# A change to a kernel

A Trainium2 kernel in Tile. Each change is traced through the code before it is run; then its result is given, and at the end why.

## The inputs

From the reference program:

~~~python
D_MODEL = 1024
BATCH = 1
SEQ = 1024
DEPTH = 1
DEC_BATCH = 8
DEC_SEQ = 4
PAST_LEN = 8192
PAGE_SIZE = 128
GM_WIDTH = D_MODEL
GM_GROUPS = 4
GM_CHUNK = 128
ML_HEADS = 4
ML_HEAD_DIM = D_MODEL // ML_HEADS
ML_WIDTH = ML_HEADS * ML_HEAD_DIM
ML_CHUNK = 64
CONV_W = 4
D_FF = -(-8 * D_MODEL // (3 * 256)) * 256
EPS = 1e-6
IN_SPLITS = (GM_WIDTH, GM_WIDTH, ML_WIDTH, ML_WIDTH, ML_WIDTH, ML_WIDTH, ML_HEADS, ML_HEADS, D_MODEL, D_MODEL)
IN_COLS = sum(IN_SPLITS)
kernel_name = "gated_gmlp_mlstm_hybrid_step"
_first_inputs = setup_inputs
_narrow_inputs = setup_inputs
~~~

The reference program's inputs, by name, type and shape:

~~~text
x_prompt: float32 [1, 1024, 1024]
x_sample: float32 [8, 4, 1024]
state_conv: float32 [1, 8, 3, 2048]
state_C: float32 [1, 8, 4, 256, 256]
state_n: float32 [1, 8, 4, 256]
state_m: float32 [1, 8, 4]
g_norm1: float32 [1, 1024]
w_in: float32 [1, 1024, 8200]
b_i: float32 [1, 4]
b_f: float32 [1, 4]
ln_g: float32 [1, 1024]
ln_b: float32 [1, 1024]
w_s: float32 [1, 4, 128, 128]
b_s: float32 [1, 4, 128]
conv_w: float32 [1, 4, 2048]
conv_b: float32 [1, 2048]
hn_g: float32 [1, 1024]
b_gate: float32 [1, 2, 1024]
w_proj_a: float32 [1, 1024, 1024]
w_proj_b: float32 [1, 1024, 1024]
w_out: float32 [1, 1024, 1024]
g_norm2: float32 [1, 1024]
w_ffn_in: float32 [1, 1024, 5632]
w_ffn_out: float32 [1, 2816, 1024]
g_final: float32 [1024]
~~~

## The kernel

This version passes the check below. Parts that the changes do not touch are left out, as marked.

~~~python
from collections import deque
from contextlib import ExitStack, nullcontext
import concourse.bass as bass
import concourse.tile as tile
from concourse import mybir
from concourse._compat import with_exitstack
from concourse.masks import make_identity
F32 = mybir.dt.float32
F32R = mybir.dt.float32r
AF = mybir.ActivationFunctionType
ALU = mybir.AluOpType
P = 128
D = 1024
TP = 1024
TS = 32
T = TP + TS
KT = D // P
H = 4
DH = 256
CW = 352
NB = 8
LT = 4
DFF = 2816
NF = DFF // P
# ... lines 25 to 27 left out
NCST = 4
# ... lines 29 to 33 left out
HT = T // 2
HC = HT // 2
# ... lines 36 to 46 left out
):
    nc = tc.nc
    PE, V, A, G, SP = nc.tensor, nc.vector, nc.scalar, nc.gpsimd, nc.sync
    sp = ctx.enter_context(tc.tile_pool(name="slots", bufs=SLOTS))
    wp = ctx.enter_context(tc.tile_pool(name="wp", bufs=2))
    cp = ctx.enter_context(tc.tile_pool(name="cp", bufs=1))
    mp = ctx.enter_context(tc.tile_pool(name="mp", bufs=2))
    scoped = ctx.enter_context(ExitStack())
    lp = scoped.enter_context(tc.tile_pool(name="lp", bufs=2))
# ... lines 56 to 60 left out
    dp = ctx.enter_context(tc.tile_pool(name="dp", bufs=1, space=bass.MemoryType.DRAM))
# ... lines 62 to 65 left out
    def f(ap):
        return ap.bitcast(F32)
# ... lines 68 to 71 left out
    act_d = dp.tile([NF, P, T], F32, name="act_d")
# ... lines 73 to 85 left out
    decB = lp.tile([P, 64], F32, bufs=1, name="decB")
# ... lines 87 to 100 left out
        for _ in range(n):
# ... lines 102 to 110 left out
    def mm(out, l, r, start, stop, more=False):
        PE.matmul(out, l, r, start=start, stop=stop, skip_group_check=more)
    def tr(out, in_):
        n = in_.shape[0]
        p0 = in_.start_partition if hasattr(in_, "start_partition") else 0
        PE.transpose(out, in_, idn[:n, :n])
    def rstd_cols(ss, n, name, scale=1.0 / D):
# ... lines 118 to 133 left out
    class TJob(Job):
        def __init__(self, src, kt, opnd, evac, ticks=1):
# ... lines 136 to 138 left out
        def prep(self, i, raw):
            kt = self.kt
# ... lines 141 to 144 left out
        def run(self):
            acc = pa.tile([P, 3, 512], F32, tag="acc", name="acc")
            for k in range(self.kt):
                hi, lo = self.opnd[k]
                for c in range(3):
                    cs = slice(c * CW, (c + 1) * CW)
                    mm(acc[:, c, :CW], self.wh[:, k], hi[:, cs], k == 0, False)
                    mm(acc[:, c, :CW], self.wh[:, k], lo[:, cs], False, False)
                for c in range(3):
                    cs = slice(c * CW, (c + 1) * CW)
# ... lines 155 to 159 left out
    def token_mm(o, t, opnd, job, k):
        hi, lo = opnd[k]
# ... lines 162 to 176 left out
    class AJob(Job):
# ... lines 178 to 186 left out
        def half(self, i, q, r):
            ms = slice(P * i, P * (i + 1))
            A.activation(self.hi[q][:, :, ms], r, AF.Copy)
            V.tensor_tensor(self.lo[q][:, :, ms], r, f(self.hi[q][:, :, ms]), op=ALU.subtract)
        def prep(self, i, raw):
            if self.hi is None:
                self.alloc()
            for q in range(2):
                self.half(i, q, raw[:, 4 * q:4 * q + 4])
            if i == 1 and self.gates:
                g = graw
                for q in range(2):
                    V.tensor_copy(self.hi[q][:, :, 256:264], g[:, 4 * q:4 * q + 4])
                    V.tensor_tensor(self.lo[q][:, :, 256:264], g[:, 4 * q:4 * q + 4],
                                    f(self.hi[q][:, :, 256:264]), op=ALU.subtract)
        def run(self):
            n = self.n
            for g in range(3):
                acc = pa.tile([P, 3, 512], F32, tag="acc", name="acc_a")
# ... lines 206 to 215 left out
            if self.after:
                self.after()
    class VStart(Job):
# ... lines 219 to 222 left out
        def prep(self, i, raw):
            self.qs[i // 2].prep(i % 2, raw)
        def run(self):
            vs = [new_v(h) for h in range(2)]
            accs = {}
            for t, q in [(t, q) for t in range(9) for q in range(2)]:
# ... lines 229 to 232 left out
                    accs[t] = pa.tile([P, 3, 512], F32, tag="acc", name="acc_v")
# ... lines 234 to 240 left out
                if q == 1 and t == 8:
                    for i in range(2):
                        r = fold(acc[:, i], self.qs[i].n)
                        G.tensor_copy(vs[i][2][:TS, 2, 0:256], r[:, 0:256])
                    V.tensor_copy(gat[:TS, t, :], r[:, 256:264])
                elif q == 1:
                    for i in range(2):
                        anchor.append(A.activation(vs[i][t // 3][:m, t % 3, 0:256], acc[:m, i, 0:256], AF.Copy,
                                                   scale=sc).ins)
# ... lines 250 to 253 left out
    def add(job):
        jobs.append(job)
        for i, (src, j) in enumerate(job.parts):
            parts.append((src, job, i))
        job_end.append(len(parts))
    def load_to(n):
        while state["loaded"] < min(n, len(parts)):
            i = state["loaded"]
            src, job, _ = parts[i]
            raw = wp.tile([P, KT, P], F32, tag="wh" if i == 3 else "raw", bufs=2 if i == 3 else 3, name="raw")
            if len(src.shape) == 4:
                n = src.shape[1] * src.shape[2]
                SP.dma_start(raw[:, :n].rearrange("p (b k) m -> p b k m", b=src.shape[1]), src)
            else:
                SP.dma_start(raw[:, :src.shape[1]], src)
            raws[i] = raw
            state["loaded"] += 1
    def prep_to(n):
        while state["prepped"] < min(n, len(parts)):
            i = state["prepped"]
            load_to(i + 1)
            _, job, j = parts[i]
# ... lines 276 to 278 left out
    def run_all(upto=None):
        upto = len(jobs) if upto is None else upto
        while state["run"] < upto:
            i = state["run"]
            n = i + 1
            while n < len(jobs) - 1 and not jobs[n].parts:
# ... lines 285 to 289 left out
    def setup_consts():
        V.memset(ones, 1.0)
        warm = mp.tile([P, 1], F32, tag="ss", name="warm")
# ... lines 293 to 296 left out
    def setup_masks():
        G.memset(maskneg, 0.0)
        G.affine_select(out=maskneg, in_=maskneg, pattern=[[1, P]], compare_op=ALU.is_ge,
                        fill=NEG, base=0, channel_multiplier=-1)
        G.memset(masks_s, 0.0)
        G.affine_select(out=masks_s, in_=masks_s, pattern=[[1, TS]], compare_op=ALU.is_ge,
                        fill=NEG, base=0, channel_multiplier=-1)
        m3 = masks_s.rearrange("p (b t) -> p b t", t=LT)
        G.affine_select(out=m3, in_=m3, pattern=[[-LT, NB], [0, LT]], compare_op=ALU.is_ge,
                        fill=NEG, base=0, channel_multiplier=1)
        G.memset(bsel, 0.0)
        b1 = bsel[:, :NB]
        G.memset(b1, 1.0)
        G.affine_select(out=b1, in_=b1, pattern=[[-LT, NB]], compare_op=ALU.is_ge,
                        fill=0.0, base=0, channel_multiplier=1)
        G.affine_select(out=b1, in_=b1, pattern=[[LT, NB]], compare_op=ALU.is_ge,
                        fill=0.0, base=LT - 1, channel_multiplier=-1)
        for q in range(4):
            G.tensor_copy(bm4[TS * q:TS * (q + 1), :], b1)
# ... lines 316 to 326 left out
    def norm_x(grp):
        w = len(grp)
        cols_n = sum(P if t < 8 else TS for t in grp)
        ss = mp.tile([P, 2], F32, tag="ss", name="ss")
        if grp[-1] == 8:
            V.memset(ss, 1.0)
        for i, t in enumerate(grp):
            n = P if t < 8 else TS
            sq = lp.tile([P, D], mybir.dt.bfloat16, tag="cst", bufs=NCST, name="sq")
            with tc.issue_after(anchor[-1]) if anchor else nullcontext():
                A.activation(sq[:n], xt.pop(t)[:n], AF.Square, accum_out=ss[:n, i:i + 1])
        return rstd_cols(ss[:, :w], P, f"n1_{grp[0]}")
    def spread(grp, r):
        rb = bank("rb_ps")
        for i, t in enumerate(grp):
            n = P if t < 8 else TS
            rw = lp.tile([P, P], F32, tag="sT", name="rw")
            V.tensor_copy(rw[:n], r[:n, i:i + 1].to_broadcast([n, P]))
            mm(rb[:, P * i:P * i + n], rw[:n], idn[:n, :n], True, True)
        return rb
    def raw_split(t, k):
        hi, lo = (a[:, P * t:P * (t + 1)] for a in hT[k])
        x = xc[t][k]
        A.activation(hi, x, AF.Copy, scale=g1c(k))
        V.scalar_tensor_tensor(lo, x, g1c(k), f(hi), op0=ALU.mult, op1=ALU.subtract)
    def split_x(grp, rb, k0, k1):
        c0 = P * grp[0]
        for k in range(k0, k1):
            hi, lo = hT[k]
            for i, t in enumerate(grp):
# ... lines 357 to 359 left out
                a = A.activation(hi[:, c0 + P * i:c0 + P * i + n], x, AF.Copy).ins
                if t > 1:
                    anchor.append(a)
                V.tensor_tensor(lo[:, c0 + P * i:c0 + P * i + n], x, f(hi[:, c0 + P * i:c0 + P * i + n]),
                                op=ALU.subtract)
                if t == 8:
                    G.tensor_copy(hi[:, T:T + TS], f(lo[:, TP:T]))
    vtiles = {}
    def new_v(h):
        vs = [S(f"v{h}_{g}")[:, :774].rearrange("p (j n) -> p j n", n=258) for g in range(3)]
        for g in range(3):
            G.memset(vs[g][:, :, 256:258], 1.0)
        vtiles[h] = vs
        return vs
    def v_evac(h):
        def ev(g, acc):
            vs = vtiles[h] if h in vtiles else new_v(h)
            n = 2 if g == 2 else 3
            A.activation(vs[g][:, 0:n, 0:256], acc[:, 0:n, 0:256], AF.Copy)
            if g == 2:
                G.tensor_copy(vs[g][:TS, 2, 0:256], fold(acc[:, 2], 256)[:, 0:256])
        return ev
    def conv_evac(kind, h, dt, dst):
        ct = 8 * kind + 2 * h + dt
        def ev(acc):
            raw = S("raw_qk")
            rs = raw[:, 1027:1083].rearrange("p (b s) -> p b s", s=7)
            G.memset(raw[:, 0:3], 0.0)
            G.tensor_copy(rs[:, :, 0:3],
                          scT[:, 24 * ct:24 * (ct + 1)].rearrange("p (b r) -> p b r", r=3))
            A.activation(raw[:, 3:707].rearrange("p (a c) -> p a c", c=CW), acc[:, 0:2, :CW], AF.Copy)
# ... lines 391 to 411 stand in the diff
        def ev(acc):
            so = S("so")
            A.activation(so[:, :T].rearrange("p (a c) -> p a c", c=CW), acc[:, :, :CW], AF.Sigmoid)
            dst[dt] = so
        return ev
    def sig_evac(i, k):
        def ev(acc):
            s = S("sig")
            A.activation(s[:, :T].rearrange("p (a c) -> p a c", c=CW), acc[:, :, :CW], AF.Sigmoid,
                         bias=bgc(i, k))
            SP.dma_start(sig_d[i][k], s[:, :T])
        return ev
    def gates():
        bc = [P, 9, 4]
        W = 36
        gs = S("gates")
        def v3(t):
            return t.rearrange("p (j h) -> p j h", h=4)
        fp, ax, e, z, z2, acc = (gs[:, W * i:W * (i + 1)] for i in range(6))
# ... lines 431 to 434 left out
        A.activation(e, ax, AF.Exp, scale=-1.0)
        V.tensor_scalar(z, e, 2.0, None, op0=ALU.add)
        V.reciprocal(z, z)
        V.tensor_tensor(z, e, z, op=ALU.mult)
        V.tensor_tensor(z2, z, z, op=ALU.mult)
# ... lines 440 to 442 left out
        V.scalar_tensor_tensor(acc, acc, 1.0, z, op0=ALU.add, op1=ALU.mult)
        V.tensor_scalar(fp, fp, 0.0, None, op0=ALU.min)
# ... lines 445 to 448 left out
        tr(ps[:W, 0:P], lg[:, 0, :])
        tr(ps[:W, P:2 * P], lg[:, 1, :])
# ... lines 451 to 457 left out
        V.memset(R0[32:W].rearrange("p (b t) -> p b t", t=LT)[:, 0:NB, 0:1], 0.0)
        V.memset(RA[32:W].rearrange("p (b t) -> p b t", t=LT)[:, 0:NB, 0:1], NEG)
        V.tensor_tensor_scan(b_[:W], R0[:W], ps[:W, 0:P], 0.0, op0=ALU.mult, op1=ALU.add)
        V.memset(b_[32:W, TS:], 0.0)
        V.tensor_tensor(g_[:W], ps[:W, P:2 * P], b_[:W], op=ALU.subtract)
# ... lines 463 to 466 left out
        tr(ps[0:1, 0:32], a_[:32, P - 1:P])
        tr(ps[0:1, 32:64], b_[:32, P - 1:P])
# ... lines 469 to 481 left out
        tr(ps[:32, 0:1], mrow[:, 0:32])
# ... lines 483 to 486 left out
        def grp(r):
            return r[32:W, 0:TS].rearrange("p (b t) -> p b t", t=LT)
        V.tensor_copy(grp(Min), stm[32:W].to_broadcast([4, NB, LT]))
# ... lines 490 to 492 left out
        V.tensor_copy(grp(ML), grp(M)[:, :, LT - 1:LT].to_broadcast([4, NB, LT]))
        V.tensor_tensor(t0[:W], g_[:W], ML[:W], op=ALU.subtract)
        V.tensor_tensor(t1[:W], b_[:W], M[:W], op=ALU.add)
        SP.dma_start(m_sample, grp(t1)[:, :, LT - 1], allow_slow_non_contiguous=True)
        V.tensor_tensor(t2[:W], Min[:W], M[:W], op=ALU.subtract)
        V.tensor_scalar(nM[:W], M[:W], -1.0, None, op0=ALU.mult)
        V.tensor_tensor(dcy[:W], Min[:W], ML[:W], op=ALU.subtract)
# ... lines 500 to 506 left out
        SP.dma_start(decB, dec_d.unsqueeze(0).to_broadcast([P, 64]))
# ... lines 508 to 511 left out
        for i, r in enumerate((g_, t0, t1, t2)):
            tr(ps[:, W * i:W * (i + 1)], r[:W])
# ... lines 514 to 517 left out
        A.activation(c2[:, 2 * W:3 * W], ps[:, 2 * W:3 * W], AF.Exp, scale=-1.0)
        A.activation(c2[:, 3 * W:4 * W], ps[:, 3 * W:4 * W], AF.Exp)
        yield
    def colv(i, j, h, n=P):
        return cols[:n, i, 4 * j + h:4 * j + h + 1]
    lead = {}
    def kt_block(kt, k, g, i):
        dt, a, b = i // 16, i // 4 % 4, i % 4
        x = k[dt][32 * a:32 * a + 32, 512 * g:512 * (g + 1)].rearrange("p (j t) -> p j t", t=P)
        V.transpose(out=kt[32 * b:32 * b + 32, :, dt, 32 * a:32 * a + 32],
                    in_=x[:, :, 32 * b:32 * b + 32])
    def new_kt():
        return S("kt")[:, :D].rearrange("p (j a c) -> p j a c", a=2, c=P)
    def mlstm_lead(h, k):
        E, wb, kt = S("E"), S("wb"), new_kt()
        lead[h] = (E, wb, kt)
        for dst, src in ((E, nm_d), (wb, wi_d)):
            SP.dma_start(dst[:, :TP].rearrange("p (j t) -> p j t", t=P),
                         src[0:32].rearrange("(j h) t -> h j t", h=H)[h:h + 1].to_broadcast([P, 8, P]))
            SP.dma_start(dst[:, TP:T], src[32 + h:33 + h, 0:TS].to_broadcast([P, TS]))
        yield
        for n in range(6):
            for i in range(16 * n // 6, 16 * (n + 1) // 6):
                kt_block(kt, k, 0, i)
            yield
        E3 = E[:, :TP].rearrange("p (j t) -> p j t", t=P)
        V.tensor_tensor(E3, E3, maskneg.unsqueeze(1).to_broadcast([P, 8, P]), op=ALU.add)
        V.tensor_tensor(E[:TS, TP:T], E[:TS, TP:T], masks_s, op=ALU.add)
        for j in range(8):
            A.activation(E3[:, j], E3[:, j], AF.Exp, bias=colv(0, j, h))
        A.activation(E[:TS, TP:T], E[:TS, TP:T], AF.Exp, bias=colv(0, 8, h, TS))
        yield
        for n in range(6):
            for i in range(16 + 16 * n // 6, 16 + 16 * (n + 1) // 6):
                kt_block(kt, k, 0, i)
            yield
    def mlstm(h, q, k, so):
        E, wb, kt0 = lead.pop(h)
        E3 = E[:, :TP].rearrange("p (j t) -> p j t", t=P)
        vs = vtiles.pop(h)
        def vt(j):
            return vs[j // 3][:, j % 3]
        cst = {}
        def load_c(b):
            c = lp.tile([P, 2, DH], F32, tag="cst", bufs=NCST, name="cst")
            SP.dma_start(c, state_C[0, b, h].rearrange("(v p) d -> p v d", p=P))
            cst[b] = c
        qk = {}
        Cx = [None, None, None]
# ... lines 567 to 594 stand in the diff
            split(*v2, vt(j)[:, 0:258])
            qw = None
            if j > 0:
                qw = lp.tile([P, 2, 2 * P], F32R, tag="cst", bufs=NCST, name="qw")
                for dt in range(2):
# ... lines 600 to 605 stand in the diff
            C1 = lp.tile([P, 2, 258], F32, tag="Cx", name="Cx")
            us = []
            for dt in range(2):
# ... lines 609 to 620 stand in the diff
            mm3(n[:, 0:258], [sT[:, i] for i in range(2)], vp, True, C0 is None)
            if C0 is not None:
                for dt in range(2):
                    mm3(n[:, 0:258], [qw[:, i, P * dt:P * (dt + 1)] for i in range(2)],
                        [Cx[2][:, i, dt] for i in range(2)], False, dt == 1)
            A.activation(vt(j)[:, 0:258], n[:, 0:258], AF.Copy)
# ... lines 627 to 646 stand in the diff
        for dt in range(2):
            SP.dma_start(C_prompt[h, dt], Cx[0][:, dt, 0:256])
        G.tensor_copy(ncol[:, 2 * h:2 * h + 2], Cx[0][:, :, 256])
# ... lines 650 to 657 stand in the diff
        V.tensor_scalar(kS, b[:TS, DH:2 * DH], colv(1, 8, h, TS), None, op0=ALU.mult)
        SP.dma_start(qs_d[h], qS)
        qb = {}
        def load_q(bb):
            t = S("qb")
            SP.dma_start(t[:, :LT * DH].rearrange("p (t d) -> p t d", d=DH),
                         qs_d[h, LT * bb:LT * (bb + 1)].unsqueeze(0).to_broadcast([P, LT, DH]))
            qb[bb] = t
        load_q(0)
        nS = lp.tile([TS, DH], F32, tag="Cx", name="nS")
        SP.dma_start(nS, state_nr[h])
        K4 = lp.tile([P, DH], F32R, tag="K4", bufs=1, name="K4")
        V4 = lp.tile([P, DH], F32R, tag="V4", bufs=1, name="V4")
        A.activation(K4[0:32], kS, AF.Copy)
        A.activation(K4[32:64], kS, AF.Copy)
        V.tensor_tensor(K4[64:96], kS, f(K4[0:32]), op=ALU.subtract)
        V.tensor_tensor(K4[96:128], kS, f(K4[0:32]), op=ALU.subtract)
        v8 = vt(8)[:TS, 0:DH]
        A.activation(V4[0:32], v8, AF.Copy)
        A.activation(V4[64:96], v8, AF.Copy)
        V.tensor_tensor(V4[32:64], v8, f(V4[0:32]), op=ALU.subtract)
        V.tensor_tensor(V4[96:128], v8, f(V4[0:32]), op=ALU.subtract)
# ... lines 680 to 686 stand in the diff
        nn = lp.tile([NB, DH], F32, tag="Cx", name="nn")
        SP.dma_start(nn, state_n[0, :, h])
        V.scalar_tensor_tensor(nn, nn, decS[:, h:h + 1], b[:NB, 128:128 + DH], op0=ALU.mult, op1=ALU.add)
        SP.dma_start(n_sample[0, :, h], nn)
        junk = lp.tile([P, DH], F32, tag="junk", bufs=1, name="junk")
        denI = lp.tile([TS, 1], F32, tag="denI", bufs=1, name="denI")
        V.tensor_tensor_reduce(junk[:TS], qS, nS, 1.0, 0.0, ALU.mult, ALU.add, denI)
        V.tensor_tensor(denI, denI, colv(3, 8, h, TS), op=ALU.mult)
        yield
        numI = lp.tile([P, 2, TS], F32, tag="numI", bufs=1, name="numI")
        for bb in range(NB):
            if bb + 1 < NB:
                load_q(bb + 1)
            km = lp.tile([P, DH], F32R, tag="kw", name="km")
            G.tensor_scalar(km, f(K4), bm4[:, bb:bb + 1], None, op0=ALU.mult)
            c = cst.pop(bb)
            qq = qb.pop(bb)
            for t in range(LT):
                for v in range(2):
                    V.tensor_tensor_reduce(junk, c[:, v], qq[:, DH * t:DH * (t + 1)], 1.0, 0.0,
                                           ALU.mult, ALU.add, numI[:, v, LT * bb + t:LT * bb + t + 1])
                yield
            b = bank("cu_ps")
            for v in range(2):
                mm(b[:, DH * v:DH * (v + 1)], V4[:, P * v:P * (v + 1)], km, True, True)
            c2 = c.rearrange("p v d -> p (v d)")
            dc = 32 + NB * h + bb
            V.scalar_tensor_tensor(c2, c2, decB[:, dc:dc + 1], b, op0=ALU.mult, op1=ALU.add)
# ... lines 715 to 718 left out
        V.tensor_tensor(numI, numI, wb[:, TP:T].unsqueeze(1).to_broadcast([P, 2, TS]), op=ALU.mult)
        yield
        b = bank("sn_ps")
        for v in range(2):
            mm(b[:TS, P * v:P * (v + 1)], numI[:, v], idn, True, False)
            mm(b[:TS, P * v:P * (v + 1)], sS, vt(8)[:TS, P * v:P * (v + 1)], False, True)
        mm(b[:TS, 256:257], sS, vt(8)[:TS, 256:257], True, True)
        A.activation(vt(8)[:TS, 0:256], b[:TS, 0:256], AF.Copy)
        V.tensor_tensor(vt(8)[:TS, 256:257], b[:TS, 256:257], denI, op=ALU.add)
        yield
        while len(so) < 2:
# ... lines 730 to 748 left out
        V.tensor_tensor(dv, den, den, op=ALU.mult)
        V.tensor_tensor(dv, dv, mv[:, :, 1], op=ALU.mult)
        V.tensor_scalar(dv, dv, EPS, None, op0=ALU.add)
        r = rsqrt_cols(dv, P, 9, "hn")
        V.tensor_tensor(den, den, r, op=ALU.mult)
        for j in range(9):
            n = P if j < 8 else TS
            V.tensor_scalar(vt(j)[:n, 0:256], vt(j)[:n, 0:256], mv[:n, j, 0:1], den[:n, j:j + 1],
                            op0=ALU.subtract, op1=ALU.mult)
        yield
        for dt in range(2):
            for g in range(3):
# ... lines 761 to 763 left out
                for j in js:
                    n = P if j < 8 else TS
                    tr(b[:, w:w + n], vt(j)[:n, P * dt:P * (dt + 1)])
# ... lines 767 to 773 left out
    def vg_evac(qr):
        def ev(g, acc):
            for j in range(3):
# ... lines 777 to 780 left out
                o = vn[t][:n, DH * qr:DH * (qr + 1)]
                A.activation(o, fold(acc[:, j], DH)[:, 0:DH] if t == 8 else acc[:n, j, 0:DH], AF.Gelu)
# ... lines 783 to 789 left out
    def ln_all():
# ... lines 791 to 801 left out
        for t in range(9):
            n = P if t < 8 else TS
            x = vn[t][:n, :D]
            V.scalar_tensor_tensor(x, x, mv[:n, t, 0:1], gm["g"][:n, :D], op0=ALU.subtract, op1=ALU.mult)
# ... lines 806 to 810 left out
    def ws_setup():
# ... lines 812 to 815 left out
        G.affine_select(out=w3, in_=w3, pattern=[[0, 4], [1, P]], compare_op=ALU.is_ge,
                        fill=0.0, base=0, channel_multiplier=-1)
        G.memset(wsS, 0.0)
        for bb in range(NB):
            SP.dma_start(wsS[LT * bb:LT * (bb + 1), :, LT * bb:LT * (bb + 1)], w3[0:LT, :, 0:LT],
# ... lines 821 to 823 left out
    def spatial(ct, u):
# ... lines 825 to 827 left out
        for half in range(2):
            b = bank("sp_ps")
            for n in range(4):
                mm(b[:, P * n:P * (n + 1)], vn[4 * half + n][:, csl], gm["w"][:, g], True, True)
# ... lines 832 to 836 left out
        mm(b[:, 0:TS], vn[8][:TS, csl], wsS[:, g], True, True)
        V.tensor_tensor(sb[:, TP:T].rearrange("p (n t) -> p n t", t=LT),
                        b[:, 0:TS].rearrange("p (n t) -> p n t", t=LT),
                        gm["bs"][:, g:g + 1, 0:LT].to_broadcast([P, NB, LT]), op=ALU.add)
        G.tensor_tensor(u[:, :T], u[:, :T], sb[:, :T], op=ALU.mult)
        SP.dma_start(a_d[ct], u[:, :T])
        yield
    us = []
    def u_evac(ct):
        def ev(acc):
            u = S("u")
            A.activation(u[:, :T].rearrange("p (a c) -> p a c", c=CW), acc[:, :, :CW], AF.Gelu)
            us.append((ct, u))
            if ct > 0:
                fill.append(spatial(*us.pop(0)))
            if ct == KT - 1:
                fill.append(spatial(*us.pop(0)))
        return ev
# ... lines 855 to 863 stand in the diff
        A.activation(hi[:, :T], f(r[:, :T]), AF.Copy)
        V.tensor_tensor(r[:, :T], f(r[:, :T]), f(hi[:, :T]), op=ALU.subtract)
    def a3(t):
        return t[:, :T].rearrange("p (a c) -> p a c", c=CW)
    b_op, a_op, m_op, h2_op = {}, {}, {}, {}
    x2 = {}
    def load_sig(i, k, store):
        s = S("sigl")
        SP.dma_start(s[:, :T], sig_d[i][k])
        store[k] = s
    sgs = [{}, {}]
    pms = {}
    def pb_evac(k):
        def ev(acc):
            s = sgs[1].pop(k)
            V.tensor_tensor(a3(s), acc[:, :, :CW], a3(s), op=ALU.mult)
            SP.dma_start(pm_d[k], s[:, :T])
# ... lines 881 to 885 left out
    def pa_evac(k):
        def ev(acc):
            s, p = sgs[0].pop(k), pms.pop(k)
            V.tensor_tensor(a3(s), acc[:, :, :CW], a3(s), op=ALU.mult)
            G.tensor_tensor(s[:, :T], s[:, :T], p[:, :T], op=ALU.add)
            hi, lo = S("mh", F32R), S("ml", F32R)
            A.activation(hi[:, :T], s[:, :T], AF.Copy)
            V.tensor_tensor(lo[:, :T], s[:, :T], f(hi[:, :T]), op=ALU.subtract)
            m_op[k] = (hi, lo)
# ... lines 895 to 898 left out
    sqa = {}
    def wo_evac(k):
        def ev(acc):
            x = x2[k]
            V.tensor_tensor(a3(x), acc[:, :, :CW], a3(x), op=ALU.add)
            if k == 0:
                sqa["a"] = S("sqa")
                G.tensor_tensor(sqa["a"][:, :T], x[:, :T], x[:, :T], op=ALU.mult)
            else:
                sq = S("sq")
                A.activation(sq[:, :T], x[:, :T], AF.Square)
                (V if k == KT - 1 else G).tensor_tensor(sqa["a"][:, :T], sqa["a"][:, :T], sq[:, :T], op=ALU.add)
            SP.dma_start(x2_d[k], x[:, :T])
        return ev
    def make_h2(k):
        hi, lo = S("h2h", F32R), S("h2l", F32R)
        A.activation(hi[:, :T], x2[k][:, :T], AF.Copy, scale=g2c(k))
# ... lines 916 to 922 stand in the diff
        b = bank("r2_ps")
        a = sqa.pop("a")
        ss = mp.tile([P, 9], F32, tag="ss9", bufs=1, name="ss9")
        V.memset(ss, 1.0)
        for t in range(9):
# ... lines 928 to 941 stand in the diff
        yield
    act = {}
    tgs = {}
    def full():
        return fp.tile([P, T], F32, tag="ft", bufs=NFT, name="ft")
    def finish_act(i, tg, tu):
        A.activation(tg, tg, AF.Silu)
        V.tensor_tensor(tu, tu, rB["r"][:, :T], op=ALU.mult)
        G.tensor_tensor(tu, tu, tg, op=ALU.mult)
        SP.dma_start(act_d[i], tu)
    def g_evac(i):
        def ev(acc):
            tg = full()
            V.tensor_tensor(a3(tg), acc[:, :, :CW], a3(rB["r"]), op=ALU.mult)
            A.activation(tg, tg, AF.Silu)
            tgs[i] = tg
        return ev
    def u2_evac(i):
        def ev(acc):
            tg, tu = tgs.pop(i), full()
            V.tensor_tensor(a3(tu), acc[:, :, :CW], a3(rB["r"]), op=ALU.mult)
            G.tensor_tensor(tu, tu, tg, op=ALU.mult)
            SP.dma_start(act_d[i], tu)
        return ev
    tf = {}
    def t_forms():
        ys = [(x2.pop(kp), x2.pop(kp + 4)) for kp in range(4)]
        def form(n, kp, y, to):
            A.activation(to[0], y, AF.Copy)
            V.tensor_tensor(to[1], y, f(to[0]), op=ALU.subtract)
            tf[n, kp] = to
# ... lines 973 to 979 stand in the diff
            V.tensor_tensor(a1, a2, a1, op=ALU.subtract)
# ... lines 981 to 999 stand in the diff
            if not any(more):
                return
            yield
    def raw_form(k0, c0):
        return lambda kp: tuple(o[:, c0:c0 + HT] for o in h2_op[k0 + kp])
    def t_form(n):
        return lambda kp: tf[n, kp]
    class SJob(Job):
        XF = (raw_form(0, 0), t_form(2), raw_form(4, 0), t_form(1), t_form(3), raw_form(4, HT), t_form(4))
        count = 0
        def __init__(self, i):
            self.i = i
            self.raw = {}
            self.sums = {}
            self.parts = [(w_ffn_in[i], self), (w_ffn_in[NF + i], self)]
            self.base = len(stream)
            self.hooks = {}
            stream.extend((self, n) for n in range(7))
        def prep(self, n, raw):
            self.raw[n] = raw
        def quad(self, r, c):
            return self.raw[r][:, 4 * c:4 * c + 4]
# ... lines 1022 to 1026 left out
        def source(self, n):
# ... lines 1028 to 1030 left out
            if n == 1:
                s1 = self.sum4("s1", q(1, 0), q(1, 1), ALU.add)
                return self.sum4("s2", s1, q(0, 0), ALU.subtract)
            if n == 2:
                return q(0, 1)
            if n == 3:
                return self.sums.pop("s1")
            if n == 4:
                return self.sum4("s3", q(0, 0), q(1, 0), ALU.subtract)
            if n == 5:
                return self.sum4("s4", q(0, 1), self.sums.pop("s2"), ALU.subtract)
            return q(1, 1)
        def form(self, n):
            w = wp.tile([P, KT, P], F32R, tag=("wh", "wl")[(self.base + n) % 2], name="wf")
            x = self.source(n)
            A.activation(w[:, 0:4], x, AF.Copy)
            V.tensor_tensor(w[:, 4:8], x, f(w[:, 0:4]), op=ALU.subtract)
            wforms[self.base + n] = w
        def run(self):
# ... lines 1050 to 1054 left out
            s1, t6, t67, s5 = x1[:, :HT], x1[:, HT:], x3[:, :HT], x3[:, HT:]
            for n, (r, first) in enumerate((("A", 1), ("B", 1), ("A", 0), ("D", 1), ("B", 0), ("D", 0), ("B", 0))):
                forms_to(self.base + n + 4)
                w = wforms.pop(self.base + n)
                for kp in range(4):
                    hi, lo = self.XF[n](kp)
                    for c in range(2):
                        cs = slice(HC * c, HC * (c + 1))
                        mm(regs[r][c], w[:, kp], hi[:, cs], bool(first) and kp == 0, False, not first)
                        mm(regs[r][c], w[:, kp], lo[:, cs], False, False, not first)
                    for c in range(2):
                        cs = slice(HC * c, HC * (c + 1))
                        mm(regs[r][c], w[:, 4 + kp], hi[:, cs], False, kp == 3, not first)
                    tick()
                if n == 0:
                    A.activation(two(s1), both["A"], AF.Copy)
                elif n == 1:
                    V.tensor_tensor(two(t6), both["B"], two(s1), op=ALU.add)
                elif n == 2:
                    tg = full()
                    V.tensor_tensor(two(tg[:, :HT]), both["A"], two(rB["r"][:, :HT]), op=ALU.mult)
                elif n == 3:
                    A.activation(two(s5), both["D"], AF.Copy)
                elif n == 4:
                    tu = full()
                    V.tensor_tensor(two(t67), both["B"], two(s1), op=ALU.add)
                    V.tensor_tensor(tu[:, HT:], t67, s5, op=ALU.add)
                elif n == 5:
                    V.tensor_tensor(two(tg[:, HT:T]), both["D"], two(t6), op=ALU.add)
                    V.tensor_tensor(tg[:, HT:], tg[:, HT:], rB["r"][:, HT:T], op=ALU.mult)
                else:
                    V.tensor_tensor(two(tu[:, :HT]), both["B"], two(s1), op=ALU.add)
# ... lines 1087 to 1091 left out
    def forms_to(n):
        while done[0] < min(n, len(stream)):
            job, k = stream[done[0]]
            if len(job.raw) < 2:
                return
            job.form(k)
# ... lines 1098 to 1100 left out
    class LateJob(TJob):
        def prep(self, i, raw):
            self.held = (i, raw)
        def late(self):
            TJob.prep(self, *self.held)
    def f2_evac(j):
        def ev(acc):
            V.tensor_tensor(a3(x2[j]), acc[:, :, :CW], a3(x2[j]), op=ALU.add)
        return ev
    class FinalJob(Job):
# ... lines 1111 to 1114 left out
        def prep(self, i, raw):
            wh, wl = ((S(n, F32R) if i > 1 else fp.tile([P, T], F32R, tag="ft", bufs=NFT, name=n))[:, :D].rearrange(
                "p (k m) -> p k m", m=P) for n in ("fwh", "fwl"))
            A.activation(wh, raw, AF.Copy)
            V.tensor_tensor(wl, raw, f(wh), op=ALU.subtract)
            self.w.append((wh, wl))
        def group(self, o, j, cs, ks):
            for i in ks:
                wh, wl = self.w[i]
                hi, lo = act[self.fs[i]]
                mm(o, wh[:, j], hi[:, cs], i == 0, False)
                mm(o, wh[:, j], lo[:, cs], False, False)
                mm(o, wl[:, j], hi[:, cs], False, i == len(self.fs) - 1)
        def evac(self, o, j, cs, w):
            if j % 2:
                V.tensor_tensor(x2[j][:, cs], o, x2[j][:, cs], op=ALU.add)
            else:
                t = S("fe")
                A.activation(t[:, :w], o, AF.Copy)
                G.tensor_tensor(x2[j][:, cs], t[:, :w], x2[j][:, cs], op=ALU.add)
        def run(self):
# ... lines 1136 to 1139 left out
            for c0, w in FCH:
                cs = slice(c0, c0 + w)
                js = list(range(KT))
                if c0 == FCH[0][0]:
                    os = {}
                    for j in range(6):
                        if j % 3 == 0:
                            acc = pa.tile([P, 3, 512], F32, tag="acc", name="acc_f")
                        os[j] = acc[:, j % 3, :w]
                        self.group(os[j], j, cs, range(nk - 1))
                    for j in range(6):
                        self.group(os[j], j, cs, [nk - 1])
                        self.evac(os[j], j, cs, w)
                    js = js[6:]
                for j in js:
                    o = bank("fin_ps")[:, :w]
                    self.group(o, j, cs, range(nk))
                    self.evac(o, j, cs, w)
                    if pend and j % 2 == 1:
                        self.out(pend.pop(0))
                while pend:
                    self.out(pend.pop(0))
                pend = list(range(c0 // P, (c0 + w + P - 1) // P))
            for t in pend:
                self.out(t)
        def out(self, t):
            n = P if t < 8 else TS
            y = S("y")
            ss = mp.tile([P, 1], F32, tag="fss", name="fss")
            if t == 8:
                bs = [bank("f_ps") for _ in range(2)]
                s2 = mp.tile([P, 2], F32, tag="ss", name="fs2")
                for q in range(2):
                    for j in range(4):
                        tr(bs[q][:n, P * j:P * (j + 1)], x2[4 * q + j][:, P * t:P * t + n])
                    A.activation(y[:n, 512 * q:512 * (q + 1)], bs[q][:n], AF.Square, accum_out=s2[:n, q:q + 1])
                V.tensor_tensor(ss[:n], s2[:n, 0:1], s2[:n, 1:2], op=ALU.add)
                r = rstd_cols(ss[:n], n, f"fin{t}")
# ... lines 1178 to 1183 left out
            b = pa.tile([P, 3, 512], F32, tag="acc", name="f_ps")
            for j in range(KT):
                tr(b[:n, j // 4, P * (j % 4):P * (j % 4 + 1)], x2[j][:, P * t:P * t + n])
            y2 = y[:n, :D].rearrange("p (a c) -> p a c", c=512)
            A.activation(y2, b[:n, 0:2], AF.Square, accum_out=ss[:n])
            r = rstd_cols(ss[:n], n, f"fin{t}")
# ... lines 1190 to 1196 left out
    graw = lp.tile([P, KT, 8], F32, tag="Cx", name="graw")
# ... lines 1198 to 1200 left out
    qs = [dict() for _ in range(H)]
    ks = [dict() for _ in range(H)]
    sos = [dict() for _ in range(H)]
# ... lines 1204 to 1211 left out
    def lead_hook(h):
        def hook(_):
# ... lines 1214 to 1217 left out
    for h in range(H):
# ... lines 1219 to 1224 left out
        add(Start(lambda h=h: fill.append(mlstm(h, qs[h], ks[h], sos[h]))))
        for _ in range((6, 3, 3, 4)[h]):
# ... lines 1227 to 1234 left out
        else:
            while gi < 16:
# ... lines 1237 to 1243 left out
    add(Start(lambda: fill.append(ln_all())))
# ... lines 1245 to 1288 left out
    add(Start(lambda: (make_h2(6), make_h2(7), fill.append(both_of(rms2(), t_forms())))))
# ... lines 1290 to 1294 left out
    def load_act(i):
        load_opnd(act_d, act, i)
# ... lines 1297 to 1299 left out
    def enter_ffn():
        nonlocal fp
        scoped.close()
        fp = ctx.enter_context(tc.tile_pool(name="fp", bufs=2))
    blocks = [list(range(6 * i, 6 * i + 6)) for i in range(3)]
    tail = list(range(18, NF))
# ... lines 1306 to 1311 left out
    def enter_s():
        nonlocal pa, pw
        drain()
        banks.close()
        pa, pw = None, banks.enter_context(tc.tile_pool(name="pw", bufs=3, space=bass.MemoryType.PSUM))
    def leave_s():
        nonlocal pa, pw
        banks.close()
        pw, pa = None, banks.enter_context(tc.tile_pool(name="pb", bufs=2, space=bass.MemoryType.PSUM))
    add(Start(enter_s))
    for i in range(NSTD, NF):
        last_s = SJob(i)
        add(last_s)
    add(Start(leave_s))
    first_f2 = LateJob(f2_src(0, 0), 6, ActView(blocks[0]), f2_evac(0))
    def after_p(n):
        def hook():
            if n == 0:
                for i in blocks[0][:4]:
# ... lines 1331 to 1337 stand in the diff
                for i in blocks[0][4:]:
                    split_opnd(act, i)
                load_x2(0)
                load_x2(1)
        return hook
    last_s.hooks = {n: after_p(n) for n in (0, 1, 5, 6)}
    def next_acts(blk, j):
        todo = (blocks + [tail])[blocks.index(blk) + 1]
        per = {1: 1, 2: 1, 3: 1, 4: 1, 5: 1, 6: 1} if len(todo) == 6 else {2: 1, 3: 1, 4: 1, 5: 1}
        n = sum(per[x] for x in per if x < j)
        return todo[n:n + per.get(j, 0)]
    for blk in blocks:
        for j in range(KT):
            if blk is blocks[0] and j == 0:
                job = first_f2
            else:
                job = TJob(f2_src(blk[0] // 6, j), 6, ActView(blk), f2_evac(j))
# ... lines 1355 to 1362 left out
        add(Start(lambda blk=blk: [act.pop(i) for i in blk]))
# ... lines 1364 to 1368 left out
    for q in range(2):
        SP.dma_start(xh[q], x_tok[:, 512 * q:512 * (q + 1)])
        for i in range(2):
            wq[i, q] = lp.tile([P, 4, P], F32, tag="cst", bufs=NCST, name="wq")
# ... lines 1373 to 1381 left out
    wz = lp.tile([P, 512], mybir.dt.bfloat16, tag="Cs", bufs=1, name="wz")
    V.memset(wz, 0.0)
    wps = bank("warm_ps")
    for _ in range(NWARM):
        mm(wps, wz[:, :P], wz, True, True)
# ... lines 1387 to 1422 left out
    def pre0(t, q):
# ... lines 1424 to 1426 left out
        if t == 0:
            fill.append(feed(2))
            fill.append(norm01())
        elif t + 2 < 9:
            fill.append(feed(t + 2))
        if t in REDO:
            fill.append(redo(REDO.index(t)))
# ... lines 1434 to 1437 left out
    anchor.append(last)
    with tc.issue_after(last), tc.manual_schedule(engines={mybir.EngineType.SP}):
        run_all(1)
        drain()
    fill.append(gates())
    run_all()
    drain()
_OUTS = [("y_prompt", (TP, D)), ("y_sample", (TS, D)), ("conv_out", (16, P, 27)), ("C_prompt", (H, 2, P, DH)),
         ("n_prompt", (P, 2 * H)), ("m_prompt", (1, H)), ("C_sample", (1, NB, H, DH, DH)),
         ("n_sample", (1, NB, H, DH)), ("m_sample", (H, NB)), ("gm_v_sample", (TS, D))]
def _arrange(i):
# ... lines 1449 to 1454 left out
    x = np.concatenate([i["x_prompt"].reshape(TP, D), i["x_sample"].reshape(TS, D)], axis=0)
# ... lines 1456 to 1460 left out
    bias = np.concatenate([i["b_i"][0], i["b_f"][0]])
    gvecs = np.concatenate([chans(i["g_norm1"]), chans(i["g_norm2"]), chans(i["hn_g"]), chans(i["b_gate"][0])], axis=1)
    vecs = np.concatenate([np.broadcast_to(bias, (P, 8)), chans(i["conv_w"][0]), chans(i["conv_b"]), sc], axis=1)
    wo = i["w_ffn_out"][0]
    out = dict(
        x_nat=x, x_tok=x_tok, x_chan=xk, gvecs=gvecs, vecs=vecs, state_C=i["state_C"], state_n=i["state_n"],
        state_nr=np.repeat(i["state_n"][0].transpose(1, 0, 2), LT, axis=1), state_m=i["state_m"][0].T,
# ... lines 1468 to 1475 left out
def _results(r):
    import numpy as np
    cv = r["conv_out"].reshape(2 * D, 27).T
    return (r["y_prompt"].reshape(1, TP, D), r["y_sample"].reshape(NB, LT, D),
            np.ascontiguousarray(cv[:3]).reshape(1, 1, 3, 2 * D),
            np.ascontiguousarray(r["C_prompt"].reshape(H, DH, DH).transpose(0, 2, 1)).reshape(1, 1, H, DH, DH),
            np.ascontiguousarray(r["n_prompt"].T).reshape(1, 1, H, DH), r["m_prompt"].reshape(1, 1, H),
            np.ascontiguousarray(cv[3:]).reshape(1, NB, 3, 2 * D), r["C_sample"], r["n_sample"],
            np.ascontiguousarray(r["m_sample"].T).reshape(1, NB, H), r["gm_v_sample"].reshape(1, NB, LT, D))
def kernel(**inputs):
# ... lines 1486 to 1491 left out
    for name, a in _arrange({k: _np.asarray(v) for k, v in inputs.items()}).items():
        arrays[f"in_{name}_dram"] = a
        args.append(nc.dram_tensor(f"in_{name}_dram", a.shape, mybir.dt.from_np(a.dtype), kind="ExternalInput").ap())
    for name, shape in _OUTS:
        args.append(nc.dram_tensor(f"out_{name}_dram", shape, F32, kind="ExternalOutput").ap())
# ... lines 1497 to 1499 left out
    return _results({name: r.results[0][f"out_{name}_dram"] for name, _ in _OUTS})
~~~

## The check

Each version is built for the chip and then run in the instruction-level simulator with its race detector on. The run must end, and the outputs must be finite and agree with the reference within bounds. A version can fail by a data race, a semaphore race, a deadlock, NaN or inf, wrong values, a read of memory that it has not written, or a refusal by the build. The simulator fills memory that was never written with NaN and refuses most reads of bytes that still belong to an earlier tile. Tile gives a tile its slot at its first write; tiles of one tag take their slots in the order in which the code first writes them, while other ready work may be reordered; a deadlock over slots is found when the kernel is built.

## Change 1, to the kernel above

~~~diff
--- before.py
+++ after.py
@@ -391,21 +391,20 @@
             A.activation(raw[:, 707:1027], acc[:, 2, 0:320], AF.Copy)
             A.activation(rs[:, :, 3:7], acc[:, 2, 320:352].rearrange("p (b t) -> p b t", t=LT), AF.Copy)
             c = S("qk")
-            cs = c[:, TP:T].rearrange("p (b t) -> p b t", t=LT)
             def w(j):
                 return cvw[:, 16 * j + ct:16 * j + ct + 1]
-            A.activation(c[:, 0:704].rearrange("p (a c) -> p a c", c=CW), acc[:, 0:2, :CW], AF.Identity,
-                         scale=w(3), bias=w(4))
-            A.activation(c[:, 704:T], acc[:, 2, :CW], AF.Identity, scale=w(3), bias=w(4))
+            A.activation(c[:, 0:1080], raw[:, 3:1083], AF.Identity, scale=w(3), bias=w(4))
             for j in range(3):
-                V.scalar_tensor_tensor(c[:, :TP], raw[:, j:j + TP], w(j), c[:, :TP],
+                V.scalar_tensor_tensor(c[:, 0:1080], raw[:, j:j + 1080], w(j), c[:, 0:1080],
                                        op0=ALU.mult, op1=ALU.add)
-                V.scalar_tensor_tensor(cs, rs[:, :, j:j + 4], w(j), cs, op0=ALU.mult, op1=ALU.add)
             co = lp.tile([P, 27], F32, tag="co", name="co")
             G.tensor_copy(co[:, 0:3], raw[:, 1024:1027])
             G.tensor_copy(co[:, 3:27].rearrange("p (b r) -> p b r", r=3), rs[:, :, 4:7])
-            A.activation(c[:, :T], c[:, :T], AF.Silu)
-            dst[dt] = c
+            A.activation(c[:, :1080], c[:, :1080], AF.Silu)
+            cs = lp.tile([P, TS], F32, tag="cs", bufs=5, name="cs")
+            G.tensor_copy(cs.rearrange("p (b t) -> p b t", t=LT),
+                          c[:, 1027:1083].rearrange("p (b s) -> p b s", s=7)[:, :, 0:4])
+            dst[dt], dst[2 + dt] = c, cs
             SP.dma_start(conv_out[ct], co)
         return ev
     def o_evac(dst, dt):
@@ -567,28 +566,24 @@
         kts, vsp = {0: kt0}, []
         def split(hi, lo, x, eng=V):
             A.activation(hi, x, AF.Copy)
-            eng.tensor_tensor(lo, x, f(hi), op=ALU.subtract)
+            return eng.tensor_tensor(lo, x, f(hi), op=ALU.subtract).ins
         def mm3(o, l, r, start, stop):
             mm(o, l[0], r[0], start, False)
             mm(o, l[0], r[1], False, False)
             mm(o, l[1], r[0], False, stop)
         def s1(j):
             js = slice(P * j, P * (j + 1))
-            if j == 0:
-                kts[1] = new_kt()
-            if j < 4:
-                for i in range(8 * j, 8 * j + 8):
-                    kt_block(kts[1], k, 1, i)
             b = bank("s_ps")
             for dt in range(2):
                 mm(b[:, 0:P], k[dt][:, js], q[dt][:, js], dt == 0, dt == 1)
             sT = lp.tile([P, 2, P], F32R, tag="sT", name="sT")
             V.scalar_tensor_tensor(E3[:, j], b[:, 0:P], 0.0625, E3[:, j], op0=ALU.mult, op1=ALU.mult)
-            split(sT[:, 0], sT[:, 1], E3[:, j])
+            after = [split(sT[:, 0], sT[:, 1], E3[:, j])]
             kt = kts[j // 4][:, j % 4].rearrange("p a c -> p (a c)")
             kw = lp.tile([P, 2, DH], F32R, tag="cst", bufs=NCST, name="kw")
             A.activation(kw[:, 0], kt, AF.Copy, scale=colv(1, j, h))
-            V.scalar_tensor_tensor(kw[:, 1], kt, colv(1, j, h), f(kw[:, 0]), op0=ALU.mult, op1=ALU.subtract)
+            after.append(V.scalar_tensor_tensor(kw[:, 1], kt, colv(1, j, h), f(kw[:, 0]),
+                                                op0=ALU.mult, op1=ALU.subtract).ins)
             if j == 0:
                 vsp.append(S("vsp", F32R)[:, :1032].rearrange("p (b i n) -> p b i n", b=2, n=258))
             v2 = [vsp[0][:, j % 2, i] for i in range(2)]
@@ -600,6 +595,7 @@
                     G.tensor_tensor(q[dt][:, js], q[dt][:, js], wb[:, js], op=ALU.mult)
                     split(*(qw[:, i, P * dt:P * (dt + 1)] for i in range(2)), q[dt][:, js], G)
             qk[j] = (sT, kw, qw, v2)
+            return after
         def s2(j):
             sT, kw, qw, vp = qk.pop(j)
             C0 = Cx[0]
@@ -609,12 +605,12 @@
                 u = bank("u_ps")
                 mm3(u[:, 0:258], [kw[:, i, P * dt:P * (dt + 1)] for i in range(2)], vp, True, True)
                 if C0 is None:
-                    V.tensor_copy(C1[:, dt], u[:, 0:258])
+                    i = V.tensor_copy(C1[:, dt], u[:, 0:258])
                 else:
-                    V.scalar_tensor_tensor(C1[:, dt], C0[:, dt], decB[:, 4 * j + h:4 * j + h + 1],
-                                           u[:, 0:258], op0=ALU.mult, op1=ALU.add)
+                    i = V.scalar_tensor_tensor(C1[:, dt], C0[:, dt], decB[:, 4 * j + h:4 * j + h + 1],
+                                               u[:, 0:258], op0=ALU.mult, op1=ALU.add)
             Cx[1] = C1
-            return sT, qw, vp
+            return [i.ins], (sT, qw, vp)
         def s3(j, sT, qw, vp):
             C0 = Cx[0]
             n = bank("n_ps")
@@ -627,20 +623,32 @@
             Cx[0] = Cx[1]
             if j < 7:
                 Cx[2] = lp.tile([P, 2, 2, 258], F32R, tag="Cs", bufs=1, name="Cs")
-                A.activation(Cx[2][:, 0], Cx[0], AF.Copy)
-                V.tensor_tensor(Cx[2][:, 1], Cx[0], f(Cx[2][:, 0]), op=ALU.subtract)
-        for _ in range(5):
+                return [split(Cx[2][:, 0], Cx[2][:, 1], Cx[0])]
+        for _ in range(7):
             yield
-        s1(0)
-        yield
-        yield
+        after = s1(0)
+        kts[1] = new_kt()
+        left = list(range(32))
+        def turn(after):
+            with ExitStack() as behind:
+                for i in after:
+                    behind.enter_context(tc.issue_after(i))
+                for i in left[:3]:
+                    kt_block(kts[1], k, 1, i)
+                del left[:3]
+        yield
+        yield
+        turn(after)
         for j in range(8):
             if j < 7:
-                s1(j + 1)
+                turn(s1(j + 1))
                 yield
-            sq = s2(j)
+            after, sq = s2(j)
+            turn(after)
             yield
-            s3(j, *sq)
+            after = s3(j, *sq)
+            if left:
+                turn(after)
             yield
         for b in range(3):
             load_c(b)
@@ -650,8 +658,8 @@
         yield
         b = bank("st_ps")
         for dt in range(2):
-            tr(b[:TS, P * dt:P * (dt + 1)], q[dt][:, TP:T])
-            tr(b[:TS, DH + P * dt:DH + P * (dt + 1)], k[dt][:, TP:T])
+            tr(b[:TS, P * dt:P * (dt + 1)], q[2 + dt])
+            tr(b[:TS, DH + P * dt:DH + P * (dt + 1)], k[2 + dt])
         qS = lp.tile([TS, DH], F32, tag="qw", name="qS")
         kS = lp.tile([TS, DH], F32, tag="qw", name="kS")
         A.activation(qS, b[:TS, 0:DH], AF.Copy)
@@ -680,7 +688,7 @@
         yield
         b = bank("ss_ps")
         for dt in range(2):
-            mm(b[:TS, 0:TS], k[dt][:, TP:T], q[dt][:, TP:T], dt == 0, dt == 1)
+            mm(b[:TS, 0:TS], k[2 + dt], q[2 + dt], dt == 0, dt == 1)
         mm(b[:TS, 128:128 + DH], bsel, kS, True, True)
         sS = lp.tile([TS, TS], F32, tag="sS", bufs=1, name="sS")
         V.scalar_tensor_tensor(sS, b[:TS, 0:TS], 0.0625, E[:TS, TP:T], op0=ALU.mult, op1=ALU.mult)
@@ -855,9 +863,9 @@
     def load_opnd(dram, dst, k):
         fetch_opnd(dram, dst, k)
         split_opnd(dst, k)
-    def fetch_opnd(dram, dst, k):
+    def fetch_opnd(dram, dst, k, queue=SP):
         r, hi = S("or", F32R), S("oh", F32R)
-        SP.dma_start(f(r[:, :T]), dram[k])
+        queue.dma_start(f(r[:, :T]), dram[k])
         dst[k] = (hi, r)
     def split_opnd(dst, k):
         hi, r = dst[k]
@@ -916,7 +924,7 @@
         V.scalar_tensor_tensor(lo[:, :T], x2[k][:, :T], g2c(k), f(hi[:, :T]),
                                op0=ALU.mult, op1=ALU.subtract)
         h2_op[k] = (hi, lo)
-    rB = {}
+    rB, mark = {}, {}
     def rms2():
         for _ in range(4):
             yield
@@ -928,14 +936,14 @@
             n = P if t < 8 else TS
             mm(b[:n, t:t + 1], a[:, P * t:P * t + n], ones, True, True)
         V.tensor_copy(ss[:, 0:8], b[:, 0:8])
-        V.tensor_copy(ss[:TS, 8:9], b[:TS, 8:9])
+        mark["ss"] = V.tensor_copy(ss[:TS, 8:9], b[:TS, 8:9]).ins
         r = rstd_cols(ss, P, "r2")
         yield
         yield
         b = bank("r2t_ps")
         tr(b[:9, :P], r)
         rr = mp.tile([9, P], F32, tag="rr", bufs=1, name="rr")
-        V.tensor_copy(rr, b[:9, :P])
+        mark["rr"] = V.tensor_copy(rr, b[:9, :P]).ins
         SP.dma_start(rs_d, rr)
         rB["r"] = S("rB")
         SP.dma_start(rB["r"][:, :T], rs_d.rearrange("j t -> (j t)").unsqueeze(0)[:, :T].to_broadcast([P, T]))
@@ -973,7 +981,8 @@
         def fresh(n):
             t = S(f"t{n}", F32R)
             return t[:, :HT], t[:, HT:T]
-        for kp, (ya, yb) in enumerate(ys):
+        def first(kp):
+            ya, yb = ys[kp]
             for k, y in ((kp, ya), (kp + 4, yb)):
                 A.activation(y[:, :T], y[:, :T], AF.Copy, scale=g2c(k))
             a1, a2, b2 = ya[:, :HT], ya[:, HT:T], yb[:, HT:T]
@@ -981,19 +990,29 @@
             V.tensor_tensor(a2, b2, a2, op=ALU.subtract)
             V.tensor_tensor(b2, b2, a1, op=ALU.subtract)
             form(2, kp, b2, fresh(2))
+        first(0)
+        yield
+        first(1)
+        while "ss" not in mark:
             yield
-        for kp, (ya, yb) in enumerate(ys):
-            form(1, kp, ya[:, :HT], fresh(1))
-            if kp % 2:
-                yield
-        for kp, (ya, yb) in enumerate(ys):
-            form(3, kp, ya[:, HT:T], fresh(3))
-            if kp % 2:
-                yield
-        for kp, (ya, yb) in enumerate(ys):
-            V.tensor_tensor(yb[:, :HT], yb[:, :HT], yb[:, HT:T], op=ALU.subtract)
-            form(4, kp, yb[:, :HT], fresh(4))
+        with tc.issue_after(mark["ss"]):
+            first(2)
+            first(3)
+        while "rr" not in mark:
             yield
+        with tc.issue_after(mark["rr"]):
+            for kp, (ya, yb) in enumerate(ys):
+                form(1, kp, ya[:, :HT], fresh(1))
+        yield
+        with tc.issue_after(mark["rr"]):
+            for kp, (ya, yb) in enumerate(ys):
+                form(3, kp, ya[:, HT:T], fresh(3))
+        yield
+        with tc.issue_after(mark["rr"]):
+            for kp, (ya, yb) in enumerate(ys):
+                V.tensor_tensor(yb[:, :HT], yb[:, :HT], yb[:, HT:T], op=ALU.subtract)
+                form(4, kp, yb[:, :HT], fresh(4))
+        yield
     def both_of(*gens):
         while True:
             more = [next(g, 0) is None for g in gens]
@@ -1331,7 +1350,7 @@
                     load_act(i)
             elif n == 1:
                 for i in blocks[0][4:]:
-                    fetch_opnd(act_d, act, i)
+                    fetch_opnd(act_d, act, i, A)
             elif n == 5:
                 first_f2.late()
             elif n == 6:
~~~

### Trace

1. The diff, in order.
- conv_evac: the convolution now runs over 1080 columns of `raw` (slot tile) into `c`. A new `cs` tile [P, 32], tag "cs", bufs=5, takes the sample columns on G. `dst` gains keys 2 and 3.
- split: returns the `.ins` of its subtract.
- s1: loses `kts[1] = new_kt()` and the 8 `kt_block` calls per trip; returns a list of two V instructions.
- s2, s3: return V instructions beside their old work.
- mlstm lead-in: 7 yields in place of 5; `kts[1]`, `left`, `turn` are new; `turn` issues 3 blocks behind given instructions.
- st_ps and ss_ps: read `q[2 + dt]`, `k[2 + dt]`.
- fetch_opnd: a `queue` argument, A for `blocks[0][4:]`.
- rms2 and t_forms: `mark` with "ss" and "rr"; forms placed under `tc.issue_after`.

2. Does the flat convolution cover only written columns? `raw[:, 0:3]` is memset, `raw[:, 3:707]` and `raw[:, 707:1027]` come from acc, and `rs` is 1027:1083 as 8 groups of 7, with 0:3 from scT and 3:7 from acc. Every column of 0..1082 is written. At j=0 the read is 0:1080, at j=2 it is 2:1082, and the Identity reads 3:1083. In bounds, and all after writers that Tile tracks.

3. Are the sample values at the right columns? Output i is the sum of w(j)·raw[i+j]. For sample b, token t the window starts at 1027+7b+t, so the result is in c at the same column. `c[:, 1027:1083]` with s=7 and `[:, :, 0:4]` picks exactly 1027+7b+t. The last is 1027+49+3 = 1079, inside the 1080 written. Prompt columns 0..1023 are as before. Columns 1024..1026 mix prompt and history but are finite and not picked. The operands of the G copy are both in SBUF, which GpSimd may touch.

4. Do the sample readers match? `tr(b[:TS, ...], q[2 + dt])` takes [P, 32], n = 128, giving [32, 128]. `mm(b[:TS, 0:TS], k[2 + dt], q[2 + dt], ...)` contracts over 128 channels and gives 32 by 32. Keys 2 and 3 are set by dt = 0 and 1. Shapes agree with the old slices `[:, TP:T]`.

5. Can five "cs" slots lock? A head holds four, from the two q and two k evacuations, until ss_ps of its mlstm. The next head's first takes the fifth, and its second waits for ss_ps. The job order between heads is in left-out lines, so nothing printed shows a cycle; this remains open but does not carry the verdict.

6. `turn` and its edges. `issue_after(i)` adds NoSync edges to V instructions traced earlier, and the transposes are on V, so the edges point backwards in code order. No cycle arises. Each call takes `left[:3]` and deletes them.

7. What must be in `kts[1]`, and when? `kt_block(kts[1], k, 1, i)` has dt = i//16, a = i//4 % 4, b = i % 4 and writes `kt[32 * b:32 * b + 32, :, dt, 32 * a:32 * a + 32]` for all four j of the group. So every one of the 32 blocks holds a corner of every kt of the group. The reader is in s1: `kt = kts[j // 4][:, j % 4]`, all 128 partitions by 256 columns. For j = 4 it is `kts[1][:, 0]`, so all 32 blocks are needed by s1(4).

8. How many blocks are traced before s1(4)? Start with 32 in `left`.
- `turn(after)` ahead of the loop: blocks 0..2, 29 left.
- Trip j=0: `turn(s1(1))` leaves 26, the turn after s2 leaves 23, the turn after s3 leaves 20.
- Trip j=1: 17, 14, 11.
- Trip j=2: 8, 5, 2.
- Trip j=3 begins with `turn(s1(j + 1))`. Python evaluates the argument s1(4) before `turn` runs.
Ten turns give 30 blocks; blocks 30 and 31 remain. The old code issued 8 in each of s1(0)..s1(3), 32 in all, ahead of s1(4).

9. Which bytes are missing? Block 30: dt=1, a=3, b=2, so partitions 64..95. Block 31: dt=1, a=3, b=3, so partitions 96..127. Both are columns 96..127 of dt=1, for each of the four j. In s1(4), `A.activation(kw[:, 0], kt, AF.Copy, scale=colv(1, j, h))` reads flat columns 224..255 on partitions 64..127 of a new slot tile with no earlier write there. The V `scalar_tensor_tensor` into kw[:, 1] reads them too.

10. Does anything else fill these bytes? `new_kt()` only calls S and views it; there is no memset. The lead's `kt_block(kt, k, 0, i)` writes a different tile, kt0. The turn in the same trip traces blocks 30 and 31 after the read, so for Tile it is a write after a read and cannot come first: it waits for the reader. The missing corner is therefore unwritten on every schedule, and for every head. The slot comes from the shared `slots` pool, where it holds an earlier tile's bytes or never-written fill.

11. The rest, briefly. `fetch_opnd(..., A)` is a DMA issued from ScalarE's queue, which the Trainium skill's "DMA: Bandwidth & Descriptors" page lists as HWDGE, and it is a plain same-width copy; `split_opnd` follows with a tracked read. In t_forms, "ss" and "rr" are set by rms2, which `both_of` advances beside it, so the two `while` loops end. form(1..4) read ya and yb after `first` of all kp is traced. Nothing there fails earlier in the run.

12. Weighing. The cs slot count is a possibility resting on unseen job order. The missing blocks 30 and 31 are certain: 10 turns of 3 give 30 before a reader that needs 32. The first thing expected is the refused read in s1(4) of head 0, of bytes of the kt tile that it never wrote; were the slot never used, its NaN fill would be what is read, which is the same fault.

Verdict before the run: it reads memory that it has not written, or goes out of bounds (chance of passing: 3 in 100).

### Result

The version read memory that it had not written, or went out of bounds.

~~~text
RuntimeError: Attempt to read data for sbuf tensor kt_1769 (id: 195) accessed memory that's potentially conflicting with
  - raw_qk_1415 (line 63, id: 168)
~~~

## Trying a fix

Step 8 found this: ten turns of three leave blocks 30 and 31 untraced at s1(4). `kt_1769` (id 195) is then likely head 0's `kts[1]`, and `raw_qk_1415` (line 63, id 168) its slot's earlier tile. Four blocks a turn supply all 32 in time.

~~~diff
--- before.py
+++ after.py
@@ -634,7 +634,7 @@
                 for i in after:
                     behind.enter_context(tc.issue_after(i))
-                for i in left[:3]:
+                for i in left[:4]:
                     kt_block(kts[1], k, 1, i)
-                del left[:3]
+                del left[:4]
         yield
         yield
~~~

The turn ahead of the loop, three in each of trips 0 and 1, and the first of trip 2 make eight turns: 32 blocks, all traced before s1(4). Later turns find `left` empty and issue nothing, and `turn(after)` behind s3 is skipped. No tile is added and the first-write order stays, so the slots that already built should build again. What remains is a later fault that this refused read hid. Chance of passing: 88 in 100.

The patched version passed the check.

The run confirms that four blocks a turn cure the refused read; the patched version was not run on a chip. It does not show which head or instruction raised the message; the try rightly marked head 0 as likely. Given up is the spread of three: the transposes now end in trip 2. By the count, one more turn ahead of the loop would also do, as eleven turns of three cover 33; this was not run. The other hunks passed only together.

## Why change 1 failed

The deciding rule is that a tile's bytes must be written before they are read. It comes from the check's description and the message. The original kernel was protected by `for i in range(8 * j, 8 * j + 8)` in s1(0) to s1(3), ahead of the read in s1(4).

A chip would be harmed (not run): by the code's order the missing transposes follow the read, so stale bytes would enter `kw` for chunk 4 and the running state `C1`.

The trace in hindsight. The forecast was right. Step 8 decided it; steps 7 and 9 supplied the need and the bytes, and both recount correctly.

Step 11 is false in "form(1..4) read ya and yb after `first` of all kp is traced": `form(2, kp, b2, fresh(2))` stands inside `first(kp)`, and only forms 1, 3 and 4 come after all four calls. The outcome is untouched.

Step 10 relied on `S`, whose body is left out; the refused read fits its reading that nothing had filled the bytes. Step 5 left the five "cs" slots open because the job order is left out. The simulator ran, so the build found no slot deadlock, and the patched version keeps those slots.

To carry over. When a block of tile writes is spread over turns in a generator, count the writes traced before the first read of the bytes that they fill, and note that in `turn(s1(j + 1))` the reader is traced before that turn's writes.
